# A change to a kernel

A Trainium2 kernel in raw Bass. Each change is traced through the code before it is run; then its result is given, and at the end why.

## The inputs

From the reference program:

~~~python
D_MODEL = 1024
BATCH = 1
SEQ = 1024
DEPTH = 1
CTX_LEN = 256
GRID_W = 64
N_MIXERS = 4
GROUP_WIDTH = D_MODEL // N_MIXERS
HEAD_DIM = 64
N_HEADS = GROUP_WIDTH // HEAD_DIM
CHUNK = 64
CONV_K = 3
GLA_GATE_RANK = 16
GLA_GATE_NORM = 16.0
RWKV_DECAY_RANK = 32
RWKV_A_RANK = 32
RWKV_G_RANK = 64
RWKV_GN_EPS = 64e-5
SSM_STATE = 128
SSM_GROUPS = 2
SSM_HPG = N_HEADS // SSM_GROUPS
SSM_XBC = GROUP_WIDTH + 2 * SSM_GROUPS * SSM_STATE
N_EXPERTS = 64
TOP_K = 8
EXPERT_DIM = 256
SHARED_DIM = 256
ROUTED_SCALE = 2.5
MOE_BLOCK = 128
RMS_EPS = 1e-6
IN_SPLITS = (
    GROUP_WIDTH, GROUP_WIDTH, GROUP_WIDTH, GROUP_WIDTH, GLA_GATE_RANK, GLA_GATE_RANK,
    GROUP_WIDTH, GROUP_WIDTH, GROUP_WIDTH, RWKV_DECAY_RANK, RWKV_DECAY_RANK, RWKV_A_RANK, RWKV_G_RANK,
    GROUP_WIDTH, SSM_XBC, N_HEADS, N_HEADS,
    3 * GROUP_WIDTH, GROUP_WIDTH, N_HEADS, N_HEADS, N_HEADS, N_HEADS,
)
IN_WIDTH = sum(IN_SPLITS)
kernel_name = "hymba_style_bidir_hybrid_moe_block"
~~~

## The kernel

This version passes the check below. Parts that the changes do not touch are left out, as marked.

~~~python
import concourse.bass as bass
from concourse import mybir
from contextlib import ExitStack
F32 = mybir.dt.float32
I32 = mybir.dt.int32
U32 = mybir.dt.uint32
ALU = mybir.AluOpType
ACT = mybir.ActivationFunctionType
AX = mybir.AxisListType
P = 128
D = 1024
KC = D // P
SEQ, CTX = 1024, 256
XT, CT = SEQ // P, CTX // P
NT = XT + CT
TOK = NT * P
GW = 256
NH, HD = 4, 64
# ... lines 19 to 31 left out
B_R, B_WL, B_GL = 1056, 1824, 1920
# ... lines 33 to 36 left out
        self.arena, self.at = arena, at
    def take(self, *shape):
        n = 1
        for s in shape:
            n *= s
        view = self.arena[:, self.at:self.at + n]
        self.at += n
        assert self.at <= self.arena.shape[1], ("SBUF is full", self.at)
        if len(shape) == 2:
            view = view.rearrange("p (a b) -> p a b", a=shape[0])
        elif len(shape) == 3:
            view = view.rearrange("p (a b c) -> p a b c", a=shape[0], b=shape[1])
        elif len(shape) == 4:
            view = view.rearrange("p (a b c d) -> p a b c d", a=shape[0], b=shape[1], c=shape[2])
        return view
# ... lines 52 to 57 left out
        self.eng, self.sem, self.n, self.shift = eng, sem, 0, 0
# ... lines 59 to 78 left out
    for _ in range(3):
# ... lines 80 to 122 left out
    TT = nc.gpsimd.tensor_tensor
# ... lines 124 to 141 left out
    sem = lambda n: ctx.semaphore(n)
    made, ident_made, zeroed, picks = (sem("constants_made"), sem("identity_made"), sem("vectors_zeroed"),
                                       sem("row_picks_made"))
    c_in, vec_in, gates_b, act_in = (sem("conditions_loaded"), sem("mod_vectors_loaded"), sem("mod_gate_bias_loaded"),
                                     sem("silu_ready"))
# ... lines 147 to 149 left out
    sq, xn_ready, turned, out = (sem("squares_summed"), sem("xn_ready"), sem("x_turned"),
                                 [sem("h_written_by_act"), sem("h_written_by_dve")])
    rows_done, rows_out, cols_done, cols_out, gate_done, gate_out, vch = (
        sem("mod_rows_done"), sem("mod_rows_out"), sem("mod_columns_turned"), sem("mod_columns_out"),
        sem("gates_spread"), sem("gates_out"), sem("front_chain"))
    W = cr.take(3, KC, D)
# ... lines 156 to 161 left out
    ss, rs, ri, rt = (cr.take(NT) for _ in range(4))
    junk = k.hT[:, 0, 0:D]
    ps = k.ps
# ... lines 165 to 172 left out
        def _(pool):
            nc.gpsimd.memset(sc, 0.0).then_inc(zeroed, 1)
            nc.gpsimd.memset(SEL, 0.0).then_inc(zeroed, 1)
            constants(nc, k, pool, made, ident_made)
            pool.wait_ge(zeroed, 2)
            for n in range(2):
                nc.gpsimd.memset(SEL[64 * n:64 * n + 1, 0], 1.0).then_inc(picks, 1)
                nc.gpsimd.memset(SEL[64 * n + 32:64 * n + 33, 1], 1.0).then_inc(picks, 1)
# ... lines 181 to 306 left out
    sem = lambda n: ctx.semaphore(name + n)
    w_ready = [sem("_w_even_loaded"), sem("_w_odd_loaded")]
    first = [sem(f"_w_first_{c}_loaded") for c in range(KC // 2)]
    used, done = sem("_w_used"), sem("_product_done")
    out = [sem("_even_product_out"), sem("_odd_product_out")]
    W = cr.take(2, KC, 512)
    view = w_in[0].rearrange("(p c) n -> p c n", c=KC)
# ... lines 314 to 326 left out
        def _(sp):
            for g, (at, width, dest, by_token) in enumerate(groups):
                if g >= 2:
                    sp.wait_ge(used, g - 1)
                if g == 0:
                    for c in range(KC // 2):
                        cs = slice(2 * c, 2 * c + 2)
                        sp.dma_start(W[:, 0, cs, 0:width], view[:, cs, at:at + width]).then_inc(first[c], 16)
                else:
                    sp.dma_start(W[:, g % 2, :, 0:width], view[:, :, at:at + width]).then_inc(w_ready[g % 2], 16)
# ... lines 337 to 364 left out
        def _(act):
            leave(act, nc.scalar.copy, 0)
        @block.vector
        def _(dve):
            leave(dve, nc.vector.tensor_copy, 1)
def project_conv(nc, k, ctx, cr, w_in, name, groups, U, C, conv_w, conv_b, T):
    sem = lambda n: ctx.semaphore(name + n)
    w_ready = [sem("_w_even_loaded"), sem("_w_odd_loaded")]
    first = [sem(f"_w_first_{c}_loaded") for c in range(KC // 2)]
    used, done = sem("_w_used"), sem("_product_done")
    out = sem("_product_out")
    w_raw, w_turned, w_out, acc, silu, tr, vch = (sem("_conv_w_loaded"), sem("_conv_w_turned"), sem("_conv_w_ready"),
                                                  sem("_conv_sum_done"), sem("_conv_silu_done"),
                                                  sem("_token_tile_ready"), sem("_conv_chain"))
    tile_out = [sem("_token_tile_out_by_act"), sem("_token_tile_out_by_dve")]
    W = cr.take(2, KC, 512)
# ... lines 381 to 385 left out
    view = w_in[0].rearrange("(p c) n -> p c n", c=KC)
# ... lines 387 to 501 left out
    sem = lambda n: ctx.semaphore("gla_" + n)
# ... lines 503 to 506 left out
    O = W0.rearrange("p (d t) (s n) -> p d (t s) n", d=2, s=2)
# ... lines 508 to 511 left out
    S, SM, tmp, tmp2 = cr.take(2, 2, 2 * HD), cr.take(2, 2, HD), cr.take(2, 2, HD), cr.take(2, 2, HD)
    glT, W2 = cr.take(TOK), cr.take(2 * GW)
    CH, DS = cr.take(4 * NT), cr.take(2 * GW)
    WG, W = cr.take(KC, 32), (W0, cr.take(KC, 2 * GW))
    view = w_in[0].rearrange("(p c) n -> p c n", c=KC)
    LOW = 3
    ROW = 32 * LOW
    wg_in, qk_in, vg_in, w2_in = (sem("low_w_loaded"), [sem(f"qk_w_{c}_loaded") for c in range(KC // 2)],
                                  sem("vg_w_loaded"), sem("gate_w_loaded"))
# ... lines 521 to 523 left out
    low_done, low_out = sem("low_rank_done"), sem("low_rank_out")
    done, out = sem("product_done"), [sem("even_product_out"), sem("odd_product_out")]
    z_ready, expd, ln, ls = sem("gate_ready"), sem("gate_exp_chain"), sem("log1p_ready"), sem("log_sigmoid_ready")
    sums, sums_out, sums_turned, dec_out = (sem("chunk_sums"), sem("chunk_sums_out"), sem("chunk_sums_turned"),
                                            sem("decays"))
    cum, exps, scaled, qk_turned, turned_out = (sem("cumulated"), sem("exps"), sem("scaled"), sem("qk_turned"),
                                                sem("qk_turned_out"))
    score, update, masked, state, result, result_out, vch = (sem("scores"), sem("updates"), sem("masked"), sem("state"),
                                                             sem("result"), sem("result_out"), sem("dve_chain"))
# ... lines 533 to 544 left out
        at = GW if (g == 0 and t < CT) else 0
# ... lines 546 to 548 left out
        def _(sp):
            sp.dma_start(WG, view[:, :, A_GL:A_GL + 32]).then_inc(wg_in, 16)
            for c in range(KC // 2):
                cs = slice(2 * c, 2 * c + 2)
                sp.dma_start(W[0][:, cs], view[:, cs, A_Q:A_Q + 2 * GW]).then_inc(qk_in[c], 16)
            sp.wait_ge(w2_zero, 1)
            for j in range(LOW):
                for d in range(2):
                    sp.dma_start(W2[32 * j + 16 * d:32 * j + 16 * d + 16, d * GW:(d + 1) * GW],
                                 gate_w2[0, d]).then_inc(w2_in, 16)
            sp.dma_start(W2[ROW:ROW + 1, :], gate_b.rearrange("a d n -> a (d n)")).then_inc(w2_in, 16)
            sp.dma_start(W[1], view[:, :, A_Q + 2 * GW:A_Q + 4 * GW]).then_inc(vg_in, 16)
        @block.gpsimd
        def _(pool):
            nc.gpsimd.memset(CH, 0.0).then_inc(ch_zero, 1)
            pool.wait_ge(ch_zero, 1)
            nc.gpsimd.tensor_copy(CH[:, 2 * NT - 2:2 * NT], k.blk[64][:, 0:P:64]).then_inc(ch_made, 1)
            nc.gpsimd.memset(QT, 0.0).then_inc(qt_zero, 1)
            nc.gpsimd.memset(S[:, 0], 0.0).then_inc(s_zero, 1)
# ... lines 568 to 812 left out
def head_norm_gate(nc, k, ctx, cr, name, O, G, norm_g, y_dram, m):
    sem = lambda n: ctx.semaphore(name + "_post_" + n)
    gain_in, silu, ready, written, vch = sem("gain_loaded"), sem("silu"), sem("ready"), sem("written"), sem("chain")
    gain = cr.take(GW)
    SQ = cr.take(XT, GW)
    GS = cr.take(XT, GW)
    Y = cr.take(XT, GW)
    ss, rs, rt = (cr.take(XT * NH) for _ in range(3))
# ... lines 821 to 823 left out
        def _(sp):
            sp.dma_start(gain, norm_g[0:1, :].to_broadcast([P, GW])).then_inc(gain_in, 16)
            sp.wait_ge(ready, 1)
            write_out(sp, Y, y_dram, m, written)
        @block.scalar
        def _(act):
            nc.scalar.activation(GS, G, ACT.Silu).then_inc(silu, 1)
        @block.vector
        def _(dve):
            chain = Chain(dve, vch)
            chain(nc.vector.tensor_tensor(Y, O[:, 0], O[:, 1], ALU.add))
            chain(nc.vector.tensor_tensor(SQ, Y, Y, ALU.mult))
            chain(nc.vector.tensor_reduce(ss, hv(SQ), AX.X, ALU.add))
            chain(nc.vector.tensor_scalar(ss, ss, 1.0 / HD, RMS_EPS, ALU.mult, ALU.add))
            rsqrt(nc, chain, ss, rs, rt)
            chain(nc.vector.tensor_tensor(hv(Y), hv(Y), over(rs, HD), ALU.mult))
            dve.wait_ge(gain_in, 16)
            chain(nc.vector.tensor_tensor(Y, Y, each(gain, XT), ALU.mult))
            dve.wait_ge(silu, 1)
            nc.vector.tensor_tensor(Y, Y, GS, ALU.mult).then_inc(ready, 1)
def decay_rates(nc, k, ctx, cr, name, raw, dt_bias, a_log, DT, A, beta_raw, BETA):
    sem = lambda n: ctx.semaphore(name + "_rate_" + n)
    par_in, v_ready, ea, ex, w_ready, ln, vch = (sem("loaded"), sem("abs_ready"), sem("exp_a_ready"),
                                                 sem("exp_ready"), sem("one_plus_ready"), sem("ln_ready"), sem("chain"))
    n = NT * 2 * NH
    bias, al = cr.take(2 * NH), cr.take(2 * NH)
# ... lines 850 to 852 left out
        def _(sp):
            sp.dma_start(bias, dt_bias.rearrange("a d h -> a (d h)").to_broadcast([P, 2 * NH])).then_inc(par_in, 16)
            sp.dma_start(al, a_log.rearrange("a d h -> a (d h)").to_broadcast([P, 2 * NH])).then_inc(par_in, 16)
        @block.scalar
        def _(act):
            act.wait_ge(par_in, 32)
            nc.scalar.activation(al, al, ACT.Exp).then_inc(ea, 1)
            act.wait_ge(v_ready, 1)
            if BETA is not None:
                nc.scalar.activation(BETA, beta_raw, ACT.Exp, scale=-1.0)
            nc.scalar.activation(u, u, ACT.Exp, scale=-1.0).then_inc(ex, 1)
            act.wait_ge(w_ready, 1)
            nc.scalar.activation(l, w, ACT.Ln).then_inc(ln, 1)
# ... lines 866 to 885 left out
def mamba(nc, k, ctx, cr, w_in, conv_w, conv_b, a_log, dt_bias, d_skip, norm_g, y_dram):
    sem = lambda n: ctx.semaphore("ssm_" + n)
# ... lines 888 to 890 left out
    RAW, DT, A = (cr.take(NT, 2 * NH) for _ in range(3))
# ... lines 892 to 896 left out
    cr = Carve(cr.arena, top)
    decay_rates(nc, k, ctx, Carve(cr.arena, cr.at), "ssm", RAW, dt_bias, a_log, DT, A, None, None)
    O = cr.take(2, XT, GW)
    top = cr.at
    SM, EX = cr.take(2, 2, 3 * NH), cr.take(2, 2, 3 * NH)
    LT, MT, XD, XE = cr.take(2, NH, P), cr.take(2, NH, P), cr.take(2, 2, GW), cr.take(2, 2, GW)
    S, tmp, tmp2 = cr.take(2, GW), cr.take(2, GW), cr.take(2, GW)
    sums_done, sums_out, caps, xe_ready, exps, mixed, outs, closed, s_zero, x_act, vch = (
        sem("sums_done"), sem("sums_out"), sem("caps"), sem("xe_ready"), sem("exps"), sem("mixed"), sem("outs_done"),
        sem("closed"), sem("state_zeroed"), sem("x_scaled"), sem("dve_chain"))
# ... lines 907 to 1037 left out
    cr = Carve(cr.arena, top)
    par_in, silu, ready, written, vch2 = (sem("post_loaded"), sem("post_silu"), sem("post_ready"), sem("post_written"),
                                          sem("post_chain"))
    gain, dsk = cr.take(GW), cr.take(NH)
    Y, SQ, GS = (cr.take(XT, GW) for _ in range(3))
    ss, rs, rt = (cr.take(XT * 2) for _ in range(3))
    with nc.Block() as block:
        @block.sync
        def _(sp):
            sp.dma_start(gain, norm_g[0:1, :].to_broadcast([P, GW])).then_inc(par_in, 16)
            sp.dma_start(dsk, d_skip[0:1, :].to_broadcast([P, NH])).then_inc(par_in, 16)
            sp.wait_ge(ready, 1)
            write_out(sp, Y, y_dram, 1, written)
        @block.scalar
        def _(act):
            nc.scalar.activation(GS, Z[:, CT:, :], ACT.Silu).then_inc(silu, 1)
# ... lines 1054 to 1092 left out
        at, prod = self.at, self.products
# ... lines 1094 to 1122 left out
        bank = lambda d, n: heads(self.b(d, n)[:, :])
        for after, what in ((0, ((self.D, 0),)), (1, ((self.D, 0),)), (2, ((self.D, 0),)),
                            (4, ((self.X, 0), (self.T1, 1))), (6, ((self.T1, 1),)), (8, ((self.T1, 1),))):
# ... lines 1126 to 1131 left out
        bank = lambda d, n: heads(self.b(d, n)[:, :])
        for after, what in ((0, ("DT",)), (1, ("DT", "Y")), (2, ("Y",)), (3, ("Y",)), (5, ("Y", "X")),
                            (7, ("Y", "X")), (9, ("Y",))):
# ... lines 1135 to 1150 left out
def half(n):
    return slice(HD * n, HD * n + HD)
# ... lines 1153 to 1157 left out
        self.b16, self.l32, self.l64, self.ident = (cr.take(HD) for _ in range(4))
# ... lines 1159 to 1169 left out
class Solve:
# ... lines 1171 to 1244 left out
        copy = self.nc.scalar.copy
# ... lines 1246 to 1257 left out
    def vector(self, dve, k, p):
# ... lines 1259 to 1262 left out
        TT, Y = self.nc.vector.tensor_tensor, self.Y[:, p % 2]
# ... lines 1264 to 1280 left out
NCH = 2 * NT
def deltanet(nc, k, ctx, cr, w_in, conv_w, a_log, dt_bias, norm_g, yT_dram):
    sem = lambda n: ctx.semaphore("dn_" + n)
    hv = heads
    H = Halves(nc, k, cr)
# ... lines 1286 to 1291 left out
    cr = Carve(cr.arena, top)
# ... lines 1293 to 1296 left out
    SQ = cr.take(4, TOK)
    RAW, V, SG, SU, SW, SL = (cr.take(NCH, 4, 2) for _ in range(6))
    GC, SS = cr.take(NCH, 2, 2), cr.take(2, NCH, 2)
    par, bias, al = cr.take(2, 2 * NH), cr.take(2, 2), cr.take(2, 2)
    par_in, ach, vch, sq, small, grams = (sem("rates_loaded"), sem("rates_act_chain"), sem("rates_chain"),
                                          sem("squares"), sem("gates_turned"), sem("norms_summed"))
    raw, u_rdy, e_rdy, w_rdy, l_rdy, gc_rdy, cum, cols, tr = (
# ... lines 1304 to 1308 left out
    with nc.Block() as block:
        @block.sync
        def _(sp):
            sp.dma_start(par[:, 0], dt_bias.rearrange("a d h -> a (d h)").to_broadcast([P, 2 * NH])).then_inc(par_in, 16)
            sp.dma_start(par[:, 1], a_log.rearrange("a d h -> a (d h)").to_broadcast([P, 2 * NH])).then_inc(par_in, 16)
# ... lines 1314 to 1378 left out
        def _(dve):
            chain = Chain(dve, vch)
            TT, TS, STT = nc.vector.tensor_tensor, nc.vector.tensor_scalar, nc.vector.scalar_tensor_tensor
# ... lines 1382 to 1426 left out
    O = cr.take(2 * XT, 2, HD)
# ... lines 1428 to 1433 left out
    S, t1, t2, RHS, UU, TQ = (cr.take(4, HD) for _ in range(6))
# ... lines 1435 to 1440 left out
    ks, rhs, us, uu, outs, moved, o_done, sch, t2_rdy, e3_used = (
# ... lines 1442 to 1451 left out
    with nc.Block() as block:
# ... lines 1453 to 1601 left out
        def _(dve):
            chain = Chain(dve, sch)
            gchain = Chain(dve, e3_used)
            TT, STT = nc.vector.tensor_tensor, nc.vector.scalar_tensor_tensor
# ... lines 1606 to 1623 left out
            def scaled(dst, src, cols, s):
# ... lines 1625 to 1683 left out
def turned_out(nc, k, ctx, cr, name, O, GZ, norm_g, yT_dram):
    sem = lambda n: ctx.semaphore(name + "_post_" + n)
    gain_in, ready, tr, yr, written, vch = (sem("gain_loaded"), sem("normed"), sem("turned"), sem("y_ready"),
                                            sem("written"), sem("chain"))
    gain = cr.take(2)
    SQ, ON = cr.take(2 * XT, 2, HD), cr.take(2 * XT, 2, HD)
    ss, rs, rt = (cr.take(2 * XT * 2) for _ in range(3))
    YT = cr.take(2, SEQ)
    fl = lambda b: b.rearrange("p c q j -> p (c q) j")
    with nc.Block() as block:
        @block.sync
        def _(sp):
            for q in range(2):
                sp.dma_start(gain[:, q:q + 1], norm_g[0:1, q * P:(q + 1) * P].rearrange("a p -> p a")).then_inc(
                    gain_in, 16)
            for n in range(4):
                q, h = n // 2, n % 2
                sp.wait_ge(yr, n + 1)
                sp.dma_start(yT_dram[q * P:(q + 1) * P, h * 512:(h + 1) * 512], YT[:, q, h * 512:(h + 1) * 512]).then_inc(
                    written, 16)
            sp.wait_ge(written, 64)
        @block.tensor
        def _(pe):
            pe.wait_ge(ready, 1)
            for n in range(4):
                q, h = n // 2, n % 2
                for c in range(8):
                    for a in range(2):
                        r = half(a)
                        last = nc.tensor.matmul(k.ps[n][r, c * HD:(c + 1) * HD], ON[r, h * 8 + c, q], k.ident[r, r],
                                                start=True, stop=True)
                last.then_inc(tr, 1)
        @block.vector
        def _(dve):
            chain = Chain(dve, vch)
            TT = nc.vector.tensor_tensor
            chain(TT(SQ, O, O, ALU.mult))
            chain(nc.vector.tensor_reduce(ss, fl(SQ), AX.X, ALU.add))
            chain(nc.vector.tensor_scalar(ss, ss, 1.0 / HD, RMS_EPS, ALU.mult, ALU.add))
            rsqrt(nc, chain, ss, rs, rt)
            TT(fl(ON), fl(O), over(rs, HD), ALU.mult).then_inc(ready, 1)
            dve.wait_ge(gain_in, 32)
            for n in range(4):
                q, h = n // 2, n % 2
                c = slice(h * 512, (h + 1) * 512)
                dve.wait_ge(tr, n + 1)
                nc.vector.scalar_tensor_tensor(YT[:, q, c], k.ps[n][:, :], gain[:, q:q + 1], GZ[:, q, c], ALU.mult,
                                               ALU.mult).then_inc(yr, 1)
def rwkv(nc, k, ctx, cr, low, w_in, w_w2, w0, a_w2, a0, g_w2, k_k, k_a, r_k, ln_g, ln_b, yT_dram):
    sem = lambda n: ctx.semaphore("rwkv_" + n)
# ... lines 1734 to 1843 stand in the diff
                    r = half(a)
                    nc.vector.tensor_copy(H.strict[r, d], k.strict[d][r, r])
# ... lines 1846 to 1867 stand in the diff
            chain(last)
# ... lines 1869 to 1898 stand in the diff
    PAIRS, FIRST = NT, CT
    expd, ready, n_ps, n_rdy, n_off, azk, q_ps, abr = (
        sem("exps"), sem("operands_ready"), sem("grams"), sem("n_ready"), sem("n_levels"), sem("azk_ready"),
        sem("query_grams"), sem("ab_ready"))
    t_ps, tb, rs, rhs, us, uu, outs, moved, o_done, och = (
        sem("turned"), sem("turned_out"), sem("right_sides"), sem("right_sides_out"), sem("u_ready"), sem("u_copied"),
        sem("out_ready"), sem("state_moved"), sem("o_written"), sem("scan_chain"))
    low_of = lambda p, d: min(chunk(2 * p, d), chunk(2 * p + 1, d))
    toks = lambda p, d: slice(low_of(p, d) * HD, (low_of(p, d) + 2) * HD)
# ... lines 1908 to 1914 left out
    with nc.Block() as block:
        @block.tensor
        def _(pe):
            def gram(bank, lhsT, rhs):
# ... lines 1919 to 1924 left out
            def gram_k(p):
# ... lines 1926 to 1929 left out
                gram(b_b, KS, ZS[:, p % 3]).then_inc(n_ps, 1)
            def gram_q(p):
# ... lines 1932 to 1935 left out
                gram(b_b, KS, RS[:, p % 3]).then_inc(q_ps, 1)
# ... lines 1937 to 2020 left out
        def _(pool):
            def gram_k(p):
                if p >= 2:
                    pool.wait_ge(inv.pe_s, (p - 2) * inv.NPE + 8)
                pool.wait_ge(n_rdy, p + 1)
                TT = nc.gpsimd.tensor_tensor
                TT(inv.N0[:, p % 2], NF, each(H.b16, 8), ALU.mult)
                TT(inv.N32[:, p % 2], NF, each(H.l32, 8), ALU.mult)
                TT(inv.N64[:, p % 2], NF, each(H.l64, 8), ALU.mult).then_inc(n_off, 1)
            weave_wide(PAIRS, None, None, gram_k, None, None, None, None, None)
        @block.scalar
        def _(act):
            def prepare(p):
                if p >= 1:
                    act.wait_ge(ready, p)
                for d in range(2):
                    t = toks(p, d)
                    src = lambda b: b[:, 2 * d:2 * d + 2, t]
# ... lines 2039 to 2056 left out
        def _(dve):
# ... lines 2058 to 2075 left out
            def gram_k(p):
# ... lines 2077 to 2079 left out
                masked(NF, b_a, H.strict).then_inc(n_rdy, 1)
                masked(AZK[:, p % 3], b_b, strictT).then_inc(azk, 1)
            def gram_q(p):
# ... lines 2083 to 2086 left out
                masked(AKR[:, p % 3], b_b, H.causal).then_inc(abr, 1)
            def result(p, u):
# ... lines 2089 to 2091 left out
                chain(TT(t1, S, four(b_s), ALU.add))
                for d in range(2):
                    last = TT(S[:, 2 * d:2 * d + 2], t1[:, 2 * d:2 * d + 2], over(DEC[:, chunk(s, d), d], HD), ALU.mult)
                last.then_inc(moved, 1)
                if p >= FIRST:
                    second = 2 * s >= NCH + 2 * CT
                    for d in range(2):
                        o, got = O[:, chunk(s, d) - 2 * CT], four(b_out)[:, 2 * d:2 * d + 2]
                        last = TT(o, o, got, ALU.add) if second else nc.vector.tensor_copy(o, got)
                    last.then_inc(o_done, 1)
                else:
                    dve.sem_inc(o_done, 1)
                dve.wait_ge(moved, s + 2)
                dve.wait_ge(o_done, s + 1)
            nc.vector.memset(S, 0.0).then_inc(moved, 1)
            dve.wait_ge(moved, 1)
            weave_wide(PAIRS, lambda stage, p: inv.vector(dve, stage, p), prepare, gram_k, gram_q, None, None, None, result)
    cr = Carve(cr.arena, free_later)
    SQ, ON = cr.take(2 * XT, 2, HD), cr.take(2 * XT, 2, HD)
    mu, ms, rs_, rt = (cr.take(2 * XT * 2) for _ in range(4))
# ... lines 2112 to 2119 stand in the diff
    fl = lambda b: b.rearrange("p c q j -> p (c q) j")
    quarter = lambda n: (n // 2, slice((n % 2) * 512, (n % 2) * 512 + 512))
# ... lines 2122 to 2128 stand in the diff
                sp.dma_start(yT_dram[q * P:(q + 1) * P, c], YT[:, q, c]).then_inc(written, 16)
# ... lines 2130 to 2136 stand in the diff
                nc.scalar.copy(GT[:, q, c], k.ps[n % 2][:, :]).then_inc(g_out, 1)
            for n in range(4):
                q, c = quarter(n)
                act.wait_ge(tr2, n + 1)
                nc.scalar.activation(YT[:, q, c], k.ps[4 + n % 2][:, :], ACT.Identity, bias=col[:, 4, q:q + 1],
                                     scale=col[:, 3, q:q + 1]).then_inc(scaled, 1)
# ... lines 2143 to 2154 stand in the diff
                q, c = quarter(n)
                if n >= 2:
                    pe.wait_ge(b_used, n - 1)
                nc.tensor.matmul(k.ps[2 + n % 2][:, :], k.blk[64], RK[:, q, c], start=True, stop=True).then_inc(bonus, 1)
            pe.wait_ge(normed, 1)
            for n in range(4):
                q, c = quarter(n)
                if n >= 2:
                    pe.wait_ge(scaled, n - 1)
                for m in range(8):
                    for a in range(2):
                        r = half(a)
                        last = nc.tensor.matmul(k.ps[4 + n % 2][r, m * HD:(m + 1) * HD], ON[r, (n % 2) * 8 + m, q],
                                                k.ident[r, r], start=True, stop=True)
                last.then_inc(tr2, 1)
        @block.vector
        def _(dve):
            chain = Chain(dve, pch)
            TT, TS, STT = nc.vector.tensor_tensor, nc.vector.tensor_scalar, nc.vector.scalar_tensor_tensor
            for q in range(2):
                last = STT(RK[:, q], R[:, q, CTX:], col[:, 2, q:q + 1], K[:, q, CTX:], ALU.mult, ALU.mult)
            last.then_inc(rk_rdy, 1)
# ... lines 2177 to 2183 left out
            TT(fl(ON), fl(O), over(rs_, HD), ALU.mult).then_inc(normed, 1)
            dve.wait_ge(rk_rdy, 1)
            for n in range(4):
                q, c = quarter(n)
                dve.wait_ge(bonus, n + 1)
                TT(RK[:, q, c], k.ps[2 + n % 2][:, :], V[:, q, CTX + c.start:CTX + c.stop], ALU.mult).then_inc(b_used, 1)
            dve.wait_ge(b_used, 4)
            for n in range(4):
                q, c = quarter(n)
                dve.wait_ge(scaled, n + 1)
# ... lines 2194 to 2196 left out
                TT(YT[:, q, c], YT[:, q, c], GT[:, q, c], ALU.mult).then_inc(yr, 1)
# ... lines 2198 to 2213 left out
def mixed_out(nc, k, ctx, cr, x, w_out, y_dram, yT_dram, xn_dram, X1, HT):
    sem = lambda n: ctx.semaphore("mix_" + n)
    w_in, y_in, x_in = [sem(f"w_{c}_loaded") for c in range(KC)], [sem("y_even"), sem("y_odd")], [sem("x_even"), sem("x_odd")]
    yt, mm, xt = sem("y_turned"), sem("product_done"), sem("xn_turned")
    ya, yd, x1, sq, xn, ha, hd, st, vch = (sem("yT_by_act"), sem("yT_by_dve"), sem("x1_ready"), sem("squares"),
# ... lines 2219 to 2225 left out
    Y, YT = cr.take(2, KY * P), cr.take(2, KY * P)
    X, XN, junk = (cr.take(2, D) for _ in range(3))
    ss, rs, ri = (cr.take(2, 1) for _ in range(3))
    rt = cr.take(1)
    ps = k.ps
    with nc.Block() as block:
# ... lines 2232 to 2290 left out
        def _(act):
            for t in range(XT + 1):
# ... lines 2293 to 2297 left out
                if t >= 1:
# ... lines 2299 to 2304 left out
                    for c in range(KC // 2):
                        last = nc.scalar.activation(HT[:, c, u * P:(u + 1) * P], ps[4][:, c * P:(c + 1) * P],
                                                    ACT.Identity, bias=k.add_col[1][0][:, c:c + 1],
                                                    scale=k.mul_col[1][0][:, c:c + 1])
# ... lines 2309 to 2340 left out
def shared_and_route(nc, k, ctx, cr, HT, router_w, router_b, wg, wu, wd, X1, base_dram, buf_dram, DST, WK, TAB, LAST,
                     IDX):
    sem = lambda n: ctx.semaphore("route_" + n)
    r_in, b_in, gu_in, d_in = sem("router_loaded"), sem("bias_loaded"), sem("gate_up_loaded"), sem("down_loaded")
    lg, sc, up, sil, hid, dn, vch = (sem("logits_ready"), sem("scores_ready"), sem("up_done"), sem("silu_done"),
                                     sem("hidden_ready"), sem("down_done"), sem("chain"))
    out, base, st = sem("product_gated"), sem("base_ready"), sem("base_stored")
    m_ready, cum, zero, tok, dst, bex_t, bex_r, zeroed, scat, idx_in, idx_f, idx_t = (
# ... lines 2349 to 2356 left out
    SG = cr.take(2, 512)
# ... lines 2358 to 2361 left out
    blk, nb_le, bx = cr.take(NTAB), cr.take(NTAB, NE), cr.take(2, NTAB)
# ... lines 2363 to 2368 left out
    with nc.Block() as block:
# ... lines 2370 to 2442 left out
        def _(act):
            act.wait_ge(lg, 1)
            nc.scalar.activation(SC, ps[0][:, :].rearrange("p (t e) -> p t e", e=NE), ACT.Sigmoid).then_inc(sc, 1)
            for n in range(4):
                act.wait_ge(up, n + 1)
                if n >= 2:
                    act.wait_ge(hid, n - 1)
                nc.scalar.activation(SG[:, n % 2], ps[1 + 2 * (n % 2)][:, :], ACT.Silu).then_inc(sil, 1)
        @block.vector
        def _(dve):
            chain = Chain(dve, vch)
            TT, TS, STT = nc.vector.tensor_tensor, nc.vector.tensor_scalar, nc.vector.scalar_tensor_tensor
# ... lines 2455 to 2543 left out
def experts(nc, k, ctx, cr, wg, wu, wd, xn_dram, y_dram, TAB, END, IDX):
# ... lines 2545 to 2556 left out
    WC, WDC = cr.take(2, 2, KC, ED), cr.take(2, D)
    SG, H, HT = cr.take(2, ED), cr.take(2, ED), cr.take(2, 2, P)
# ... lines 2559 to 2600 left out
        def _(pool):
            def gather(b):
                hold(pool, idx, b.n + 1)
                nc.gpsimd.indirect_dma_start(
                    out=G[:, b.q], out_offset=None, in_=xn_dram,
                    in_offset=bass.IndirectOffsetOnAxis(ap=ID[:, b.q], axis=0)).then_inc(g_in[b.q], 16)
            with pool.Fori(0, TRIPS + 1) as t:
                for off in range(2):
                    gather(Turn(t, off))
# ... lines 2610 to 2778 left out
def combine(nc, k, ctx, cr, base_dram, DST, WK, y_dram, final_g, out):
    sem = lambda n: ctx.semaphore("fin_" + n)
    NB = 2 * TOPK
    BY_DVE = 3
# ... lines 2783 to 2796 left out
        def _(pool):
            for n in range(XT * TOPK):
                t, s = n // TOPK, n % TOPK
                if t >= 2 and s < BY_DVE:
                    pool.wait_ge(used, (t - 2) * BY_DVE + s + 1)
                if t >= 2 and s == BY_DVE:
                    pool.wait_ge(summed, t - 1)
                nc.gpsimd.indirect_dma_start(
                    out=G[:, n % NB], out_offset=None, in_=y_dram,
                    in_offset=bass.IndirectOffsetOnAxis(ap=DST[:, t, s:s + 1], axis=0)).then_inc(g_in[n % NB], 16)
        @block.sync
        def _(sp):
            sp.dma_start(FG, final_g.rearrange("(a n) -> a n", a=1).to_broadcast([P, D])).then_inc(gain_in, 16)
            for t in range(XT):
                sp.dma_start(X1[:, t], base_dram[t * P:(t + 1) * P, :]).then_inc(base_in[t], 16)
            for t in range(XT):
                sp.wait_ge(ready, t + 1)
                sp.dma_start(out[0, t * P:(t + 1) * P, :], OUT[:, t % 2]).then_inc(st[t % 2], 16)
            for s in st:
                sp.wait_ge(s, 16 * (XT // 2))
# ... lines 2817 to 2884 left out
def block_kernel(nc, io, out):
    ctx = ExitStack()
    with ctx:
# ... lines 2888 to 2892 left out
        yT_dram = nc.dram_tensor("mixed_turned", (2 * GW, SEQ), F32, kind="Internal").ap()
# ... lines 2894 to 2922 left out
        DST, WK = small.take(XT, TOPK).bitcast(I32), small.take(XT, TOPK)
# ... lines 2924 to 2960 left out
~~~

## The check

Each version is built for the chip and then run in the instruction-level simulator with its race detector on. The run must end, and the outputs must be finite and agree with the reference within bounds. A version can fail by a data race, a semaphore race, a deadlock, NaN or inf, wrong values, a read of memory that it has not written, or a refusal by the build. The simulator fills memory that was never written with NaN and refuses most reads of bytes that still belong to an earlier tile.

## Change 1, to the kernel above

~~~diff
--- before.py
+++ after.py
@@ -1734,110 +1734,192 @@
     DECAY = -(2.718281828459045 ** -0.5)
     RKV = cr.take(6, TOK)
     free_later = cr.at
-    SIG, CUM = cr.take(4, TOK), cr.take(4, TOK)
-    gT = cr.take(TOK)
+    SIG = cr.take(4, TOK)
+    CUM = cr.take(4, TOK)
+    W = [Carve(cr.arena, cr.at - 4 * TOK).take(KC, 384)]
+    WGT = cr.take(TOK)
     DEC = cr.take(NCH, 2, 2)
     col = cr.take(6, 2)
+    bias = cr.take(7)
     MT = cr.take(2, HD)
+    H = Halves(nc, k, cr)
+    KZ, KB, TV = cr.take(2, TOK), cr.take(2, TOK), cr.take(NCH, 2, HD)
     top = cr.at
-    wT, aT = cr.take(TOK), cr.take(TOK)
-    project(nc, k, ctx, Carve(cr.arena, cr.at), w_in, "rwkv", [
-        (B_R, 384, RKV[:, 0:3], False), (B_R + 384, 384, RKV[:, 3:6], False),
-        (B_WL, 64, wT, False), (B_WL + 64, 32, aT, False), (B_GL, 64, gT, False)])
+    aT = cr.take(TOK)
+    W.append(cr.take(KC, 384))
+    M01 = cr.take(TOK)
+    WL = M01.rearrange("p (c n) -> p c n", c=KC)
+    W2, A2 = cr.take(2 * GW), cr.take(GW)
+    SQ = cr.take(2, TOK)
     R, K, V = RKV[:, 0:2], RKV[:, 2:4], RKV[:, 4:6]
     lo = Carve(cr.arena, low)
-    H = Halves(nc, k, lo)
-    KZ, KB, TV, O = lo.take(2, TOK), lo.take(2, TOK), lo.take(NCH, 2, HD), lo.take(2 * XT, 2, HD)
-    W2, A2, G2 = cr.take(2 * GW), cr.take(GW), cr.take(GW)
-    SQ, RN, AT, M01 = cr.take(2, TOK), cr.take(2, TOK), cr.take(2, TOK), cr.take(TOK)
-    w_zero, w_in_s, v_in, act_in, mm, sig, sq, ss, ln, vch = (
-        sem("w2_zeroed"), sem("w2_loaded"), sem("vectors_loaded"), sem("lowrank_ready"), sem("logits_ready"),
-        sem("sigmoids_out"), sem("squares"), sem("square_sums"), sem("norm_logs"), sem("prep_chain"))
-    kap, tr, cums, decs = sem("keys_scaled"), sem("v_turned"), sem("cumulated"), sem("decays_ready")
-    eps, vsum = sem("norms_ready"), sem("sums_with_eps")
-    out = [sem("v_out_by_act"), sem("v_out_by_dve")]
+    O = lo.take(2 * XT, 2, HD)
+    view = w_in[0].rearrange("(p c) n -> p c n", c=KC)
+    wl_in, kv_in, vr_in, w_zero, w2_in, a2_in, v_in, b_in = (
+        sem("low_w_loaded"), [sem(f"kv_w_{c}_loaded") for c in range(KC // 2)], sem("vr_w_loaded"),
+        sem("w2_zeroed"), sem("w2_loaded"), sem("a2_loaded"), sem("vectors_loaded"), sem("biases_loaded"))
+    low_done, a_out, tanh, gate_in = sem("low_rank_done"), sem("a_low_out"), sem("w_low_out"), sem("g_low_out")
+    done, out, mm, sig, sq, ss, ln, vch, eps_set = (
+        sem("product_done"), sem("product_out"), sem("logits_ready"), sem("sigmoids_out"), sem("squares"),
+        sem("square_sums"), sem("norm_logs"), sem("prep_chain"), sem("eps_set"))
+    kap, tr, tv_out, cums, decs = (sem("keys_scaled"), sem("v_turned"), sem("v_out"), sem("cumulated"),
+                                   sem("decays_ready"))
     blocks = [(0, 512), (512, 512), (1024, 256)]
+    late = [(CTX, 512), (CTX + 512, 512)]
     jobs = [(g, b) for g in range(6) for b in range(3)]
+    mains = [(m, to, span) for m, to in enumerate((2, 3, 4, 5, 0, 1)) for span in (blocks if to >= 2 else late)]
+    bank = lambda p: k.ps[(p + 3) % 4]
+    K_DONE, V_DONE, GATED = 6, 12, 9
+    SQUARES, NORMS, ROOTS, TURNS = 7, 9, 10, 12
     with nc.Block() as block:
         @block.sync
         def _(sp):
-            sp.wait_ge(w_zero, 3)
+            for at, w, to in ((B_WL, 64, 0), (B_GL, 64, 64), (B_WL + 64, 32, 128)):
+                sp.dma_start(WL[:, :, to:to + w], view[:, :, at:at + w]).then_inc(wl_in, 16)
+            for c in range(KC // 2):
+                cs = slice(2 * c, 2 * c + 2)
+                sp.dma_start(W[0][:, cs], view[:, cs, B_R + GW:B_R + GW + 384]).then_inc(kv_in[c], 16)
+            sp.wait_ge(w_zero, 1)
             for d in range(2):
-                sp.dma_start(W2[32 * d:32 * d + 32, d * GW:(d + 1) * GW], w_w2[0, d]).then_inc(w_in_s, 16)
-            sp.dma_start(W2[64:65, :], w0.rearrange("a d n -> a (d n)")).then_inc(w_in_s, 16)
-            sp.dma_start(A2[0:32, :], a_w2[0]).then_inc(w_in_s, 16)
-            sp.dma_start(A2[32:33, :], a0).then_inc(w_in_s, 16)
-            sp.dma_start(G2[0:64, :], g_w2[0]).then_inc(w_in_s, 16)
+                sp.dma_start(W2[32 * d:32 * d + 32, d * GW:(d + 1) * GW], w_w2[0, d]).then_inc(w2_in, 16)
+            for j in range(4):
+                sp.dma_start(A2[32 * j:32 * j + 32, :], a_w2[0]).then_inc(a2_in, 16)
+            for g in range(6):
+                src = w0[0:1, g // 2] if g < 4 else a0
+                sp.dma_start(bias[:, g:g + 1], src[0:1, (g % 2) * P:(g % 2 + 1) * P].rearrange("a p -> p a")).then_inc(
+                    b_in, 16)
+            sp.dma_start(W[1][:, :, 0:P], view[:, :, B_R + 640:B_R + 768]).then_inc(vr_in, 16)
+            sp.dma_start(W[1][:, :, P:384], view[:, :, B_R:B_R + GW]).then_inc(vr_in, 16)
             for n, v in enumerate((k_k, k_a, r_k.rearrange("a h d -> a (h d)"), ln_g, ln_b)):
                 for q in range(2):
                     sp.dma_start(col[:, n, q:q + 1], v[0:1, q * P:(q + 1) * P].rearrange("a p -> p a")).then_inc(v_in, 16)
+        @block.tensor
+        def _(pe):
+            pe.wait_ge(wl_in, 48)
+            for n, (a, w) in enumerate(blocks):
+                for c in range(KC):
+                    nc.tensor.matmul(k.ps[4 + n][:, 0:w], WL[:, c, 0:P], k.hT[:, c, a:a + w], start=(c == 0),
+                                     stop=(c == KC - 1))
+                for c in range(KC):
+                    j = slice(32 * (c % 4), 32 * (c % 4) + 32)
+                    last = nc.tensor.matmul(k.ps[n][j, 0:w], WL[:, c, P:160], k.hT[:, c, a:a + w], start=(c < 4),
+                                            stop=(c >= 4))
+                last.then_inc(low_done, 1)
+            def logits(n):
+                if n == 0:
+                    pe.wait_ge(w2_in, 32)
+                    pe.wait_ge(a2_in, 64)
+                    pe.wait_ge(tanh, 3)
+                    pe.wait_ge(gate_in, 3)
+                if n >= 4:
+                    pe.wait_ge(sig, n - 3)
+                (g, b), (a, w) = jobs[n], blocks[jobs[n][1]]
+                if g < 4:
+                    ins = nc.tensor.matmul(k.ps[4 + n % 4][:, 0:w], W2[0:64, g * P:(g + 1) * P], WGT[0:64, a:a + w],
+                                           start=True, stop=True)
+                else:
+                    ins = nc.tensor.matmul(k.ps[4 + n % 4][:, 0:w], A2[:, (g - 4) * P:(g - 3) * P], aT[:, a:a + w],
+                                           start=True, stop=True)
+                ins.then_inc(mm, 1)
+            def key_sums(n):
+                if n == 0:
+                    pe.wait_ge(sig, len(jobs))
+                    pe.wait_ge(sq, 1)
+                if n >= 4:
+                    pe.wait_ge(ln, n - 3)
+                a, w = blocks[n % 3]
+                nc.tensor.matmul(k.ps[4 + n % 4][:, 0:w], k.blk[64], SQ[:, n // 3, a:a + w], start=True,
+                                 stop=True).then_inc(ss, 1)
+            def turn_v(n):
+                if n == 0:
+                    pe.wait_ge(out, V_DONE)
+                    pe.wait_ge(ln, 4)
+                if n >= 2:
+                    pe.wait_ge(tv_out, n - 1)
+                for c in range(4):
+                    for q in range(2):
+                        for a in range(2):
+                            r = half(a)
+                            at = (c * 2 + q) * HD
+                            last = nc.tensor.matmul(k.ps[6 + n % 2][r, at:at + HD],
+                                                    V[r, q, (4 * n + c) * HD:(4 * n + c + 1) * HD], k.ident[r, r],
+                                                    start=True, stop=True)
+                last.then_inc(tr, 1)
+            for p, (m, to, (a, w)) in enumerate(mains):
+                if p == 1:
+                    pe.wait_ge(a_out, 3)
+                if m == 3:
+                    pe.wait_ge(vr_in, 32)
+                if p >= 4:
+                    pe.wait_ge(out, p - 3)
+                for c in range(KC):
+                    if p == 0 and c % 2 == 0:
+                        pe.wait_ge(kv_in[c // 2], 16)
+                    last = nc.tensor.matmul(bank(p)[:, 0:w], W[m // 3][:, c, (m % 3) * P:(m % 3 + 1) * P],
+                                            k.hT[:, c, a:a + w], start=(c == 0), stop=(c == KC - 1))
+                last.then_inc(done, 1)
+                for n in (2 * p, 2 * p + 1):
+                    if n < len(jobs):
+                        logits(n)
+                for n in (2 * (p - NORMS), 2 * (p - NORMS) + 1):
+                    if 0 <= n < 6:
+                        key_sums(n)
+                for n in (2 * (p - TURNS), 2 * (p - TURNS) + 1):
+                    if 0 <= n < 5:
+                        turn_v(n)
         @block.scalar
         def _(act):
-            nc.scalar.activation(wT[0:64, :], wT[0:64, :], ACT.Tanh).then_inc(act_in, 1)
-            act.wait_ge(kap, 1)
-            for q in range(2):
-                last = nc.scalar.activation(SQ[:, q], RN[:, q], ACT.Square)
-            last.then_inc(sq, 1)
-            for n, (g, b) in enumerate(jobs):
-                act.wait_ge(mm, n + 1)
-                a, w = blocks[b]
-                dst = SIG[:, g, a:a + w] if g < 4 else AT[:, g - 4, a:a + w]
-                nc.scalar.activation(dst, k.ps[n % 4][:, 0:w], ACT.Sigmoid).then_inc(sig, 1)
-            act.wait_ge(eps, 1)
-            nc.scalar.activation(SQ, SQ, ACT.Ln).then_inc(ln, 1)
-            act.wait_ge(ln, 1)
-            nc.scalar.activation(SQ, SQ, ACT.Exp, scale=-0.5).then_inc(ln, 1)
-            for n in range(0, 5, 2):
-                act.wait_ge(tr, n + 1)
-                nc.scalar.copy(TV[:, 4 * n:4 * n + 4], k.ps[4 + n % 2][:, :].rearrange(
-                    "p (c q j) -> p c q j", c=4, q=2)).then_inc(out[0], 1)
+            for n, (a, w) in enumerate(blocks):
+                act.wait_ge(low_done, n + 1)
+                nc.scalar.activation(WGT[0:64, a:a + w], k.ps[4 + n][0:64, 0:w], ACT.Tanh).then_inc(tanh, 1)
+            for n, (a, w) in enumerate(blocks):
+                nc.scalar.activation(WGT[64:P, a:a + w], k.ps[4 + n][64:P, 0:w], ACT.Sigmoid).then_inc(gate_in, 1)
+            act.wait_ge(b_in, 96)
+            act.wait_ge(eps_set, 1)
+            for p, (m, to, (a, w)) in enumerate(mains):
+                act.wait_ge(done, p + 1)
+                nc.scalar.copy(RKV[:, to, a:a + w], bank(p)[:, 0:w]).then_inc(out, 1)
+                for n in (2 * p, 2 * p + 1):
+                    if n < len(jobs):
+                        (g, b), (ja, jw) = jobs[n], blocks[jobs[n][1]]
+                        act.wait_ge(mm, n + 1)
+                        dst = SIG[:, g, ja:ja + jw] if g < 4 else KB[:, g - 4, ja:ja + jw]
+                        nc.scalar.activation(dst, k.ps[4 + n % 4][:, 0:jw], ACT.Sigmoid,
+                                             bias=bias[:, g:g + 1]).then_inc(sig, 1)
+                if p == SQUARES:
+                    act.wait_ge(kap, 1)
+                    for q in range(2):
+                        last = nc.scalar.activation(SQ[:, q], KZ[:, q], ACT.Square)
+                    last.then_inc(sq, 1)
+                for n in (2 * (p - ROOTS), 2 * (p - ROOTS) + 1):
+                    if 0 <= n < 6:
+                        ja, jw = blocks[n % 3]
+                        act.wait_ge(ss, n + 1)
+                        if n == 0:
+                            act.wait_ge(ss, 2)
+                        nc.scalar.activation(SQ[:, n // 3, ja:ja + jw], k.ps[4 + n % 4][:, 0:jw], ACT.Ln,
+                                             bias=bias[:, 6:7]).then_inc(ln, 1)
+                if p == ROOTS + 2:
+                    act.wait_ge(ln, 6)
+                    nc.scalar.activation(SQ, SQ, ACT.Exp, scale=-0.5).then_inc(ln, 1)
+                for n in (2 * (p - TURNS - 1), 2 * (p - TURNS - 1) + 1):
+                    if 0 <= n < 4:
+                        act.wait_ge(tr, n + 1)
+                        nc.scalar.copy(TV[:, 4 * n:4 * n + 4], k.ps[6 + n % 2][:, :].rearrange(
+                            "p (c q j) -> p c q j", c=4, q=2)).then_inc(tv_out, 1)
+            act.wait_ge(tr, 5)
+            nc.scalar.copy(TV[:, 16:20], k.ps[6][:, :].rearrange("p (c q j) -> p c q j", c=4, q=2)).then_inc(tv_out, 1)
             act.wait_ge(cums, 1)
             for d in range(2):
                 ends = CUM[:, 2 * d:2 * d + 2].rearrange("p q (c j) -> p c q j", j=HD)[:, :, :, (HD - 1) * (1 - d)]
                 last = nc.scalar.activation(DEC[:, :, d], ends, ACT.Exp, scale=DECAY)
             last.then_inc(decs, 1)
-        @block.tensor
-        def _(pe):
-            pe.wait_ge(w_in_s, 96)
-            pe.wait_ge(act_in, 1)
-            for n, (g, b) in enumerate(jobs):
-                if n >= 4:
-                    pe.wait_ge(sig, n - 3)
-                a, w = blocks[b]
-                if g < 4:
-                    ins = nc.tensor.matmul(k.ps[n % 4][:, 0:w], W2[0:65, g * P:(g + 1) * P], wT[0:65, a:a + w],
-                                           start=True, stop=True)
-                else:
-                    ins = nc.tensor.matmul(k.ps[n % 4][:, 0:w], A2[0:33, (g - 4) * P:(g - 3) * P], aT[0:33, a:a + w],
-                                           start=True, stop=True)
-                ins.then_inc(mm, 1)
-            pe.wait_ge(sq, 1)
-            for q in range(2):
-                for b, (a, w) in enumerate(blocks):
-                    n = q * 3 + b
-                    if n >= 2:
-                        pe.wait_ge(vsum, n - 1)
-                    nc.tensor.matmul(k.ps[6 + n % 2][:, 0:w], k.blk[64], SQ[:, q, a:a + w], start=True,
-                                     stop=True).then_inc(ss, 1)
-            for n in range(5):
-                if n >= 2:
-                    pe.wait_ge(out[n % 2], (n - 2) // 2 + 1)
-                for c in range(4):
-                    for q in range(2):
-                        for a in range(2):
-                            r = half(a)
-                            at = (c * 2 + q) * HD
-                            last = nc.tensor.matmul(k.ps[4 + n % 2][r, at:at + HD],
-                                                    V[r, q, (4 * n + c) * HD:(4 * n + c + 1) * HD], k.ident[r, r],
-                                                    start=True, stop=True)
-                last.then_inc(tr, 1)
         @block.vector
         def _(dve):
             chain = Chain(dve, vch)
             TT, TS, STT = nc.vector.tensor_tensor, nc.vector.tensor_scalar, nc.vector.scalar_tensor_tensor
             nc.vector.memset(W2[0:64, :], 0.0).then_inc(w_zero, 1)
-            nc.vector.memset(wT[64:65, :], 1.0).then_inc(w_zero, 1)
-            nc.vector.memset(aT[32:33, :], 1.0).then_inc(w_zero, 1)
+            nc.vector.memset(bias[:, 6:7], 1e-6).then_inc(eps_set, 1)
             H.build(nc, k, chain)
             for d in range(2):
                 for a in range(2):
@@ -1846,22 +1928,18 @@
                     nc.vector.tensor_copy(MT[r, d], k.strictT[d][r, r])
                     last = nc.vector.tensor_copy(H.causal[r, d], k.incl[d][r, r])
             chain(last)
-            nc.vector.memset(M01, 1.0)
+            for n, (a, w) in enumerate(blocks):
+                dve.wait_ge(low_done, n + 1)
+                nc.vector.tensor_copy(aT[:, a:a + w], k.ps[n][:, 0:w]).then_inc(a_out, 1)
+            chain(nc.vector.memset(M01, 1.0))
+            chain(nc.vector.memset(M01[:, ::HD], 0.0))
             dve.wait_ge(v_in, 160)
-            TS(col[:, 5], col[:, 1], -1.0, 1.0, ALU.mult, ALU.add)
+            chain(TS(col[:, 5], col[:, 1], -1.0, 1.0, ALU.mult, ALU.add))
+            dve.wait_ge(out, K_DONE)
             for q in range(2):
-                last = TS(RN[:, q], K[:, q], col[:, 0, q:q + 1], None, ALU.mult)
+                last = TS(KZ[:, q], K[:, q], col[:, 0, q:q + 1], None, ALU.mult)
             last.then_inc(kap, 1)
             dve.wait_ge(kap, 1)
-            chain(nc.vector.memset(M01[:, ::HD], 0.0))
-            for q in range(2):
-                for b, (a, w) in enumerate(blocks):
-                    n = q * 3 + b
-                    dve.wait_ge(ss, n + 1)
-                    last = TS(SQ[:, q, a:a + w], k.ps[6 + n % 2][:, 0:w], 1e-6, None, ALU.add)
-                    last.then_inc(vsum, 1)
-            dve.wait_ge(vsum, 6)
-            dve.sem_inc(eps, 1)
             dve.wait_ge(sig, len(jobs))
             for g in range(4):
                 last = nc.vector.tensor_tensor_scan(CUM[:, g], M01, SIG[:, g], 0.0, ALU.mult, ALU.add)
@@ -1869,30 +1947,27 @@
             ends = CUM[:, 2:4].rearrange("p q (c j) -> p (q c) j", j=HD)[:, :, HD - 1:HD].to_broadcast(
                 [P, 2 * NCH, HD])
             chunks = lambda b: b.rearrange("p q (c j) -> p (q c) j", j=HD)
-            REV = RN
             TT(SIG[:, 0:2], CUM[:, 0:2], SIG[:, 0:2], ALU.subtract)
-            dve.wait_ge(ln, 2)
-            chain(STT(KZ, RN, -1.0, SQ, ALU.mult, ALU.mult))
+            dve.wait_ge(ln, 7)
+            chain(STT(KZ, KZ, -1.0, SQ, ALU.mult, ALU.mult))
+            for q in range(2):
+                last = TS(SQ[:, q], KB[:, q], col[:, 1, q:q + 1], col[:, 5, q:q + 1], ALU.mult, ALU.add)
+            chain(last)
+            STT(KB, KZ, -1.0, KB, ALU.mult, ALU.mult)
+            chain(TT(K, K, SQ, ALU.mult))
+            REV = SQ
             chain(TT(chunks(REV), ends, chunks(CUM[:, 2:4]), ALU.subtract))
             chain(TT(CUM[:, 2:4], REV, SIG[:, 2:4], ALU.add))
             nc.vector.tensor_copy(SIG[:, 2:4], REV).then_inc(cums, 1)
-            STT(KB, KZ, -1.0, AT, ALU.mult, ALU.mult)
-            for q in range(2):
-                last = TS(SQ[:, q], AT[:, q], col[:, 1, q:q + 1], col[:, 5, q:q + 1], ALU.mult, ALU.add)
-            chain(last)
-            chain(TT(K, K, SQ, ALU.mult))
-            for n in range(1, 5, 2):
-                dve.wait_ge(tr, n + 1)
-                nc.vector.tensor_copy(TV[:, 4 * n:4 * n + 4], k.ps[4 + n % 2][:, :].rearrange(
-                    "p (c q j) -> p c q j", c=4, q=2)).then_inc(out[1], 1)
             dve.wait_ge(cums, 1)
     INC, EXC = CUM, SIG
     cr = Carve(cr.arena, top)
     inv = Solve(nc, sem, cr, H, k.ps[0:3])
-    ZS, RS, AZK, ABR, AKR = (cr.take(3, 8, HD) for _ in range(5))
+    ZS, RS, AZK, ABR, AKR = (lo.take(3, 8, HD) for _ in range(5))
     BS, KS = cr.take(8, HD), cr.take(8, HD)
     TB, TK = cr.take(2, 8, HD), cr.take(2, 8, HD)
-    S, t1, RHS, UU = (cr.take(4, HD) for _ in range(4))
+    S, t1 = (lo.take(4, HD) for _ in range(2))
+    RHS, UU = (cr.take(4, HD) for _ in range(2))
     E = Carve(cr.arena, 12 * P).take(3, 8, HD)
     NF = Carve(cr.arena, 4 * P).take(8, HD)
     b_a, b_b, b_u, b_out, b_s = k.ps[3], k.ps[4], k.ps[5], k.ps[6], k.ps[7]
@@ -2112,8 +2187,8 @@
     RK, YT = cr.take(2, SEQ), cr.take(2, SEQ)
     cr = Carve(cr.arena, top)
     GT, G2 = cr.take(2, SEQ), cr.take(GW)
-    g2_in, gsig, normed, rk_rdy, gate, bonus, tr2, scaled, yr, written, pch = (
-        sem("post_g2_loaded"), sem("post_gate_sigmoid"), sem("post_normed"), sem("post_rk_ready"), sem("post_gate"),
+    g2_in, normed, rk_rdy, gate, bonus, tr2, scaled, yr, written, pch = (
+        sem("post_g2_loaded"), sem("post_normed"), sem("post_rk_ready"), sem("post_gate"),
         sem("post_bonus"), sem("post_turned"), sem("post_scaled"), sem("post_y_ready"), sem("post_written"),
         sem("post_chain"))
     g_out, b_used = sem("post_gate_out"), sem("post_bonus_added")
@@ -2122,7 +2197,7 @@
     with nc.Block() as block:
         @block.sync
         def _(sp):
-            sp.dma_start(G2[0:64, :], g_w2[0]).then_inc(g2_in, 16)
+            sp.dma_start(G2[64:P, :], g_w2[0]).then_inc(g2_in, 16)
             for n in range(4):
                 q, c = quarter(n)
                 sp.wait_ge(yr, n + 1)
@@ -2130,7 +2205,6 @@
             sp.wait_ge(written, 64)
         @block.scalar
         def _(act):
-            nc.scalar.activation(gT[0:64, :], gT[0:64, :], ACT.Sigmoid).then_inc(gsig, 1)
             for n in range(4):
                 q, c = quarter(n)
                 act.wait_ge(gate, n + 1)
@@ -2143,12 +2217,11 @@
         @block.tensor
         def _(pe):
             pe.wait_ge(g2_in, 16)
-            pe.wait_ge(gsig, 1)
             for n in range(4):
                 q, c = quarter(n)
                 if n >= 2:
                     pe.wait_ge(g_out, n - 1)
-                nc.tensor.matmul(k.ps[n % 2][:, :], G2[0:64, q * P:(q + 1) * P], gT[0:64, CTX + c.start:CTX + c.stop],
+                nc.tensor.matmul(k.ps[n % 2][:, :], G2[64:P, q * P:(q + 1) * P], WGT[64:P, CTX + c.start:CTX + c.stop],
                                  start=True, stop=True).then_inc(gate, 1)
             pe.wait_ge(rk_rdy, 1)
             for n in range(4):
~~~

### Trace

1. The hunks in order.
- Layout: `W[0]` is carved over `CUM`. `gT` becomes `WGT`. `bias` is new. `H`, `KZ`, `KB`, `TV` move from `lo` to `cr`. `WL` aliases `M01`. `RN` and `AT` vanish.
- sync: split weight loads, six bias columns, four copies of `a_w2`.
- tensor: low-rank products in banks 0-2 and 4-6, 16 main products in banks 0-3, and `logits`, `key_sums`, `turn_v` in banks 4-7.
- scalar: all main evacuations, plus tanh, sigmoids, Ln and Exp.
- vector: `aT` copies, M01, KZ/KB/K in place, REV = SQ.
- scan: `ZS`..`AKR`, `S`, `t1` go to `lo`.
- post: the gate uses partitions 64-127, and `gsig` is gone.

2. Are the weight columns right? B_R = 1056, so R is 1056-1311, K 1312-1567, V 1568-1823, and B_WL = 1824. `W[0]` holds 384 columns from B_R+256: both halves of K and the first half of V. `W[1]` holds B_R+640..767 (second half of V), then R. `mains` sends m = 0..5 to 2,3,4,5,0,1 with `W[m // 3]` and column block m % 3. m=3 gives W[1] block 0, V's second half, to slot 5. m=4 gives block 1, R, to slot 0. All match.

3. Low-rank step. WL is 8 × 160 = 1280 elements, exactly M01. Three DMAs give 48, and PE waits 48. The a-part writes quadrant j = c % 4 with start for c < 4 and stop for c >= 4, so quadrant 0 gets c=0 and 4, quadrant 3 gets c=3 and 7. Could one quadrant's start clear another's bits? The Trainium skill's PSUM page puts the clear at bank × written quadrants, so the four groups stand apart. `aT` thus holds four partial sums on 128 partitions. `A2` repeats `a_w2` on each 32 rows, so the K=128 product adds them up.

4. Biases. For g < 4, `w0[0:1, g // 2]` with half g % 2 agrees with W2 columns g*P (d = g // 2). g = 4, 5 take halves 0 and 1 of a0. Six DMAs make 96, and ACT waits 96. Column 6 is eps, guarded by `eps_set`. W2 rows 0-63 are zeroed before the DMAs by `w_zero`, and the biases now come from `bias` in the activation, so the two removed memsets of ones rows are not missed.

5. Main banks: p=0 uses bank 3, which the low-rank step leaves alone. p=1 uses bank 0 after `a_out` 3. p=4 returns to bank 3 after `out` 1, and p=15 uses bank 2 after `out` 12, which covers p=11. Mains number 4×3 + 2×2 = 16. p=9 is the first m=3 and waits `vr_in` 32.

6. Logits: n=0 writes bank 4 after tanh 3 and gate_in 3. n=4 waits sig 1. n=17, at p=8, waits sig 14, meaning job 13 in the same bank 5. Does this lock? At p PE needs at most sig 2p-2, which ACT produces in trip p-1, and that needs only `done` p and the mm of trip p-1. It drains. A `g >= 4` job starts at n=12, long after `a_out` 3.

7. Key norms. K_DONE = 6 covers p=0..5, both K halves. DVE raises `kap`; ACT at p=7 squares KZ into SQ. PE at p=9 waits sig 18 (ACT p=8) and sq. key_sums 0,1 come at p=9, 2,3 at p=10, 4,5 at p=11. n=4 waits ln 1, made by ACT at p=10, whose `done` 11 PE already issued at p=10. Ln(n) overwrites only the SQ block that key_sums(n) read, after ss n+1. At p=12 ACT has ln 6 and Exp brings it to 7, the value DVE awaits.

8. turn_v: p=12 does n=0,1 in banks 6,7, after `ln` 4 (key_sums 2,3 were there) and `out` 12 (p=11, V complete). p=13: n=2 waits tv_out 1; ACT makes it in trip 13 after done 14, issued before turn_v(2). p=14: n=4 waits tv_out 3, made in ACT's trip 14 after done 15, also issued first. The last tile is read after tr 5 from bank 6. No cycle. Halves a=0 and a=1 write different quadrants, so row tiles do not share a bank × quadrant.

9. Overlays: can the CUM scan hit W[0] while PE reads it? W[0] serves m = 0..2, p = 0..8. DVE waits sig 18, whose last increment follows mm 18, issued after main 8; the skill's TensorE page has matmuls complete in program order. M01 over WL: DVE has passed low_done 3 before the memset.

10. DVE arithmetic. KB holds the sigmoid a. SQ becomes a·k_a + (1-k_a) and is chained before KB is overwritten. KB = -KZ·a uses the chained KZ; K·SQ is chained before REV reuses SQ. In the old code KB came from AT with the same formula. Line 1868, `chain(last)`, orders the scans before their readers. ACT reads the ends of CUM after `cums`, as before.

11. R is now written only for tokens 256..1279. Who reads the first 256? Post reads `R[:, q, CTX:]` only. In the scan the lines that form RS are left out. For p < FIRST = 2, `result` writes no O, and R does not enter the state update shown. Stale arena numbers there would be harmless if finite; whether every byte had an earlier writer is not visible. This stays a modest risk.

12. Space. `lo` needs 2048 + 7680 + 512 = 10240 elements, the size of hT (8 × 1280); the old use was 9728 plus H, which is 512 if H's four printed tiles are joined by strict and causal. In the scan, `cr` grows by 8199 and loses 8192, so 7 elements. Prep ends 17159 elements past the old top; the absolute total cannot be formed. PE reads hT only in the prep block, and O, ZS and the others are written in the next.

13. Post: `free_later` tiles need 4096 + 128 + 4096 = 8320, under the 10240 of SIG and CUM, so WGT survives. G2 and WGT both start at partition 64, K = 64. No wait on `gsig` remains. Semaphores: 28 plus gsig before, 29 now; the supply does not shrink.

14. Weighing: orders, banks and counts all close. The riskiest new access is the CUM scan over W[0], closed by `dve.wait_ge(sig, len(jobs))`. What remains is the unwritten context part of R, and the unseen space total. The forecast is a pass.

Verdict before the run: it passes the check (chance of passing: 82 in 100).

### Result

The version passed the check. It also gave the right result on a Trainium2 chip.

## Why change 1 passed

A near version failed with a semaphore race:

~~~text
SemaphoreRace: Activation (I-10361) waits for semaphore $110 rwkv_biases_loaded >= 96, which can be met by DVE (I-10463) (incremented it to 16), SP (I-10001) (incremented it to 32), SP (I-10002) (incremented it to 48), SP (I-10003) (incremented it to 64), SP (I-10004) (incremented it to 80), SP (I-10005) (incremented it to 96) and also by SP (I-10001) (incremented it to 32), SP (I-10002) (incremented it to 48), SP (I-10003) (incremented it to 64), SP (I-10004) (incremented it to 80), SP (I-10005) (incremented it to 96), SP (I-10006) (incremented it to 112): on hardware the wait may pass after either.
~~~

From that version to this one:

~~~diff
--- before.py
+++ after.py
@@ -1760,7 +1760,7 @@
         sem("w2_zeroed"), sem("w2_loaded"), sem("a2_loaded"), sem("vectors_loaded"), sem("biases_loaded"))
     low_done, a_out, tanh, gate_in = sem("low_rank_done"), sem("a_low_out"), sem("w_low_out"), sem("g_low_out")
-    done, out, mm, sig, sq, ss, ln, vch, sch = (
+    done, out, mm, sig, sq, ss, ln, vch, eps_set = (
         sem("product_done"), sem("product_out"), sem("logits_ready"), sem("sigmoids_out"), sem("squares"),
-        sem("square_sums"), sem("norm_logs"), sem("prep_chain"), sem("scan_ready"))
+        sem("square_sums"), sem("norm_logs"), sem("prep_chain"), sem("eps_set"))
     kap, tr, tv_out, cums, decs = (sem("keys_scaled"), sem("v_turned"), sem("v_out"), sem("cumulated"),
                                    sem("decays_ready"))
@@ -1876,4 +1876,5 @@
                 nc.scalar.activation(WGT[64:P, a:a + w], k.ps[4 + n][64:P, 0:w], ACT.Sigmoid).then_inc(gate_in, 1)
             act.wait_ge(b_in, 96)
+            act.wait_ge(eps_set, 1)
             for p, (m, to, (a, w)) in enumerate(mains):
                 act.wait_ge(done, p + 1)
@@ -1919,5 +1920,5 @@
             TT, TS, STT = nc.vector.tensor_tensor, nc.vector.tensor_scalar, nc.vector.scalar_tensor_tensor
             nc.vector.memset(W2[0:64, :], 0.0).then_inc(w_zero, 1)
-            nc.vector.memset(bias[:, 6:7], 1e-6).then_inc(b_in, 16)
+            nc.vector.memset(bias[:, 6:7], 1e-6).then_inc(eps_set, 1)
             H.build(nc, k, chain)
             for d in range(2):
~~~

The easiest place to break is the bias table. Six DMAs and one DVE memset fill its seven columns, and ACT reads them as the sigmoid bias and as the epsilon of `ACT.Ln`. The six DMAs raise `b_in` to 96, so `act.wait_ge(b_in, 96)` needs all of them. The memset of `bias[:, 6:7]` has `eps_set`, which ACT awaits on its own.

In the near version the memset also added 16 to `b_in`, so the total was 112 while the wait stayed at 96. The message names both ways to meet it: DVE (I-10463) with five DMAs, I-10001 to I-10005, or the six DMAs, I-10001 to I-10006, alone. After the first, the last bias column may be missing; after the second, the memset may be. The wait proves neither. Its rule, from the message, is that different sets of increments must not be able to meet one wait; the Trainium skill's DMA page likewise warns that another transfer's increments can fill a count.

The overlays hold too. `dve.wait_ge(sig, len(jobs))` keeps the `CUM` scan behind the last product that reads `W[0]`: job 17 is issued after main product 8, and matmuls complete in order.

The trace in hindsight. The forecast was right. Step 4 decided it: "Six DMAs make 96, and ACT waits 96", with column 6 under `eps_set`; this is exactly what the near version lacked. Step 9 closed the overlays.

Step 6 has one false detail: it says ACT produces sig 2p-2 "in trip p-1". That count is job 2p-3, done in trip p-2; at p=8, sig 14 comes from job 13 in trip 6. The absence of a lock still follows.

The pass settles the doubts of steps 11 and 12 over the unwritten context part of R and the total space. Both rested on left-out lines, as did the size assumed for `H` in step 12.

To carry over. When a change lets a table be filled by several DMAs and a memset, add up every increment of the semaphore awaited: either the wait equals the full total, or each increment that it leaves out is ordered after the wait or after the increments that it counts, or each kind of producer has its own semaphore and wait.
